# A change to a kernel

A Trainium2 kernel in Tile. Each change is traced through the code before it is run; then its result is given, and at the end why.

## The inputs

From the reference program:

~~~python
D_MODEL = 1024
BATCH = 1
SEQ = 512
DEPTH = 2
M_HEADS = 4
M_HEAD_DIM = 128
M_WIDTH = M_HEADS * M_HEAD_DIM
M_CONV = 4
M_CHUNK = 128
M_INIT = -1e30
ROPE_DIM = 64
ROPE_THETA = 10000.0
S_HEADS = 8
S_HEAD_DIM = ROPE_DIM
S_WIDTH = S_HEADS * S_HEAD_DIM
S_KV_RANK = 256
IDX_HEADS = 4
IDX_DIM = ROPE_DIM
IDX_TOPK_MAX = 256
S_QBLOCK = 64
DA_HEADS = 4
DA_HEAD_DIM = ROPE_DIM
DA_V_DIM = 2 * DA_HEAD_DIM
DA_WIDTH = DA_HEADS * DA_V_DIM
DA_QBLOCK = 128
N_BRANCH = 3
BRANCH_WIDTH = 512
FF_DIM = ((8 * D_MODEL + 3 * 256 - 1) // (3 * 256)) * 256
EPS = 1e-6
_SEG_SIZES = (
    2 * M_WIDTH,
    M_WIDTH,
    M_WIDTH,
    2 * M_HEADS,
    S_WIDTH,
    S_KV_RANK,
    IDX_HEADS * IDX_DIM,
    IDX_DIM,
    IDX_HEADS,
    2 * DA_HEADS * DA_HEAD_DIM,
    2 * DA_HEADS * DA_HEAD_DIM,
    DA_WIDTH,
    N_BRANCH * D_MODEL,
)
IN_COLS = sum(_SEG_SIZES)
EXPAND = 2
D_INNER = EXPAND * D_MODEL
NEG = -1e30
A_WIDTH = D_INNER // 2
POOL_SIZES = (2, 4, 8, 16)
B_GROUPS = 4
def setup_inputs(seed=0):
    out = dict(first_inputs(seed))
    for name, value in second_inputs(seed + 1).items():
        if name != "x":
            out[name + "_2"] = value
    return out
def setup_inputs(seed=0):
    import zlib
    import numpy as np
    out = dict(_drawn_inputs(seed))
    spreads = {}
    factors = {'b_gate': 6.873,
     'mlstm_conv_b': 3.14,
     'mlstm_norm_g': 5.177,
     'dsa_kv_norm_g': 8.0,
     'dsa_q_norm_g': 8.0,
     'dsa_k_norm_g': 8.0,
     'diff_q_norm_g': 4.37,
     'diff_k_norm_g': 4.245,
     'diff_lambda': 4.205,
     'diff_out_norm_g': 3.55,
     'even_norm_2': 7.877,
     'even_pool_scale_2': 8.0,
     'even_bs_2': 8.0,
     'odd_norm_2': 8.0}
    for name, (base, spread) in spreads.items():
        noise = np.random.default_rng([zlib.crc32(name.encode()), seed]).standard_normal(out[name].shape)
        drawn = base * np.exp(spread * noise) if base else spread * noise
        out[name] = __import__('jax').numpy.asarray(drawn.astype(out[name].dtype))
    for name, factor in factors.items():
        out[name] = (out[name] * factor).astype(out[name].dtype)
    return out
~~~

## The kernel

This version passes the check below. Parts that the changes do not touch are left out, as marked.

~~~python
import math
from contextlib import ExitStack
import concourse.bass as bass
import concourse.tile as tile
from concourse import mybir
from concourse._compat import with_exitstack
from concourse.masks import make_identity
FT = mybir.dt.float32
FR = mybir.dt.float32r
AF = mybir.ActivationFunctionType
OP = mybir.AluOpType
AX = mybir.AxisListType
P = 128
D = 1024
T = 512
NT = T // P
KD = D // P
# ... lines 18 to 21 left out
C_MQK, C_MV, C_MO, C_IF, C_SQ, C_CKV, C_IK, C_DQ, C_DK, C_DV, C_G = (
    0, 1024, 1536, 2048, 2056, 2568, 3080, 3148, 3660, 4172, 4684)
SLOTS = 8
NDIL = 3
DILS = (1, 4, 16)
POOLS = (2, 4, 8, 16)
class Net:
    def __init__(self, ctx, tc, ins, out, dumps=None):
        self.tc, self.nc, self.ins, self.out = tc, tc.nc, ins, out
        self.dumps = dumps or {}
        self.n = 0
        pool = lambda name, **kw: ctx.enter_context(tc.tile_pool(name=name, bufs=1, **kw))
        self.cp = pool("cp")
        self.wp = pool("wp")
        self.sp = pool("sp")
        self.tp = pool("tp")
        self.pp = pool("pp", space=bass.MemoryType.PSUM)
        self.dp = pool("dp", space=bass.MemoryType.DRAM)
    def tile(self, pool, shape, tag, bufs, dt=FT):
# ... lines 41 to 51 stand in the diff
        return self.tile(self.tp, (P, n), "small", 40)
    def ps(self, tag="g", shape=(P, T)):
        return self.tile(self.pp, shape, tag, {"g": 4, "s": 2, "t": 2}[tag])
    def dump(self, name, ap):
        if name in self.dumps:
# ... lines 57 to 63 stand in the diff
            lo = self.tile(self.wp, (P, a, b), "wlo", 4, FR)
            f = lambda t: t.rearrange("p a b -> p (a b)")
# ... lines 66 to 68 left out
    def units(self, w, r0, nk, c0, n):
        step = max(1, 1024 // n)
        out = []
        for k in range(0, nk, step):
            kn = min(step, nk - k)
            src = w[r0 + k * P:r0 + (k + kn) * P, c0:c0 + n].rearrange("(k p) n -> p k n", p=P)
            hi, lo = self.unit(src, kn, n)
            out += [(hi[:, j, :], lo[:, j, :]) for j in range(kn)]
        return out
    def gemm(self, x, w, n, evac, side, tail):
        nc = self.nc
        nk = len(w)
        no = NT if side == "A" else n // P
        wide = n if side == "A" else T
        ps = [self.ps("g") for _ in range(no)]
        def step(k, o):
            xh, xl = x[k]
            wh, wl = w[k]
            s = slice(o * P, (o + 1) * P)
            if side == "A":
                ops = ((xh[:, s], wh), (xh[:, s], wl), (xl[:, s], wh))
            else:
                ops = ((wh[:, s], xh), (wh[:, s], xl), (wl[:, s], xh))
            for j, (a, b) in enumerate(ops):
                nc.tensor.matmul(ps[o][:, :wide], a, b, start=(k == 0 and j == 0), stop=(k == nk - 1 and j == 2))
        for k in range(nk - tail):
            for o in range(no):
                step(k, o)
# ... lines 97 to 103 stand in the diff
    def rstd(self, ss, n, count):
        nc = self.nc
        ms = self.small(n)
        nc.vector.tensor_scalar(ms, ss, 1.0 / count, EPS, op0=OP.mult, op1=OP.add)
        r = self.small(n)
# ... lines 109 to 120 stand in the diff
    def transpose4(self, srcs):
        tr = self.ps("t")
        for j, s in enumerate(srcs):
            self.nc.tensor.transpose(tr[:, j * P:(j + 1) * P], s, self.ident)
        return tr
    def setup(self):
        nc, ins = self.nc, self.ins
        cp = self.cp
# ... lines 129 to 132 left out
        self.xd = [ins["x"][0, i * P:(i + 1) * P, :] for i in range(NT)]
# ... lines 134 to 140 stand in the diff
        self.xT = [(self.xh[:, k, :], self.xl[:, k, :]) for k in range(KD)]
        self.master = cp.tile([P, T], FT, name="master")
        nc.gpsimd.memset(self.master, 0.0)
        self.tri = self.master[:, 3 * P:]
        nc.gpsimd.affine_select(self.tri, self.tri, pattern=[[-1, P]], compare_op=OP.is_ge, fill=NEG,
                                base=0, channel_multiplier=1)
# ... lines 147 to 152 left out
        self.last = cp.tile([P, P], FT, name="last")
        nc.gpsimd.memset(self.last, 0.0)
        nc.gpsimd.affine_select(self.last, self.last, pattern=[[0, P]], compare_op=OP.not_equal, fill=1.0,
# ... lines 156 to 163 stand in the diff
        xn = [self.tmp(), self.tmp()]
        ss = self.small(2)
# ... lines 166 to 174 left out
    def norm(self, g1d):
        gb = self.s4((P, D))
        self.bcast_load(gb, g1d)
        for i in range(NT):
            xn = self.normed(i, gb)
            for hf in range(2):
                tr = self.transpose4([xn[hf][:, j * P:(j + 1) * P] for j in range(4)])
                tr3 = tr.rearrange("p (k t) -> p k t", t=P)
                ks, ts = slice(hf * 4, hf * 4 + 4), slice(i * P, (i + 1) * P)
                self.split(self.xh[:, ks, ts], self.xl[:, ks, ts], tr3)
    @staticmethod
    def swapped(ap3):
# ... lines 187 to 210 stand in the diff
        self.bcast_load(g, g1d)
        nc.vector.tensor_mul(c, self.rc, g[:, None, :].to_broadcast([P, NT, 64]))
        for a, b in ((0, 32), (32, 0)):
# ... lines 214 to 221 stand in the diff
    def scores(self, ps, w, q, k, ts):
        nc = self.nc
        nc.tensor.matmul(ps[:, :w], q[0][:, ts], k[0][:, :w], start=True, stop=False)
        nc.tensor.matmul(ps[:, :w], q[0][:, ts], k[1][:, :w], start=False, stop=False)
# ... lines 226 to 232 stand in the diff
        return s
    def probs_T(self, p, w, dst):
        nc = self.nc
        tr = self.ps("t")
        for j in range(w // P):
            nc.tensor.transpose(tr[:, j * P:(j + 1) * P], p[:, j * P:(j + 1) * P], self.ident)
# ... lines 239 to 245 stand in the diff
            for h in range(4):
                ps = self.ps("s")
# ... lines 248 to 254 stand in the diff
                else:
                    nc.vector.scalar_tensor_tensor(wk, r[:, :w], iw[:, i, h:h + 1], wk, op0=OP.mult, op1=OP.add)
# ... lines 257 to 302 stand in the diff
                pr = []
                for c in range(2):
                    hp = slice(c * 64, c * 64 + 64)
# ... lines 306 to 309 left out
                r = self.small(2)
                nc.vector.reciprocal(r, tot)
# ... lines 312 to 322 stand in the diff
                ss = self.small(1)
                nc.scalar.activation(sq, y[:, i, :], AF.Square, accum_out=ss)
# ... lines 325 to 328 left out
    def lam(self, lam2d, li):
# ... lines 330 to 337 left out
        nc.vector.reduce_sum(s, pr, axis=AX.X)
        nc.scalar.activation(s, s, AF.Exp)
        out = self.tile(self.tp, (P, 1), "lamn", 1)
# ... lines 341 to 347 stand in the diff
        nc.scalar.copy(z[:, 3:3 + T], ps)
        y = self.tmp()
        nc.vector.tensor_scalar(y, z[:, 0:T], cw[:, 0, j:j + 1], cb[:, j:j + 1], op0=OP.mult, op1=OP.add)
        for a in range(1, 4):
# ... lines 352 to 358 stand in the diff
        S = (P, NT, 4)
# ... lines 360 to 362 left out
        nc.scalar.activation(e, a, AF.Exp, scale=-1.0)
# ... lines 364 to 374 left out
        ps = self.ps("t")
        nc.tensor.matmul(ps[:, :16], self.upto, lf.rearrange("p a b -> p (a b)"), start=True, stop=True)
        b = self.tile(self.tp, S, "gb2", 2)
        c = self.tile(self.tp, S, "gb2", 2)
# ... lines 379 to 385 stand in the diff
        nc.vector.memset(mp, NEG)
        C = None
# ... lines 388 to 399 stand in the diff
            nc.vector.reduce_max(mm[:, 0:4], dm, axis=AX.X)
# ... lines 401 to 412 left out
            nc.vector.tensor_scalar(e[:, 12:16], mm[:, 4:8], -1.0, None, op0=OP.mult)
# ... lines 414 to 438 stand in the diff
                    nc.vector.tensor_add(den[:, h:h + 1], den[:, h:h + 1], it[:, P:P + 1])
                else:
# ... lines 441 to 449 stand in the diff
                    else:
                        nc.vector.scalar_tensor_tensor(newC[:, h, :], C[:, h, :], e[:, 4 + h:5 + h], cp[:, :P + 1],
                                                       op0=OP.mult, op1=OP.add)
                sq = self.tile(self.tp, (P, P), "sq", 2)
# ... lines 454 to 462 left out
            r = self.rstd(ss, 4, P)
# ... lines 464 to 470 stand in the diff
            for pr in range(2):
                hi, lo = yT.pairs[pr]
                self.split(hi[:, :, ts], lo[:, :, ts], tr3[:, pr * 2:pr * 2 + 2, :])
    def chunks(self, n):
        out = Chunks()
        for a in range(0, n, 2):
            w = min(2, n - a)
            hi, lo = self.s4((P, w, T), FR), self.s4((P, w, T), FR)
# ... lines 479 to 497 stand in the diff
        w = ins["w_in"][li]
        self.norm(ins["norm_mix_g"][li])
        cgs, sgs = self.lay((P, 4, NT, 64)), self.lay((P, 4, NT, 64))
        cs = {n: self.rope_gains(ins[f"{n}_norm_g"][li], cgs[:, j], sgs[:, j])
              for j, n in enumerate(("dsa_q", "dsa_k", "diff_q", "diff_k"))}
        gkv = self.tile(self.tp, (P, 256), "gkv", 1)
        self.bcast_load(gkv, ins["dsa_kv_norm_g"][li])
        gout = self.tile(self.tp, (P, P), "gout", 1)
        self.bcast_load(gout, ins["diff_out_norm_g"][li])
        lamn, keep = self.lam(ins["diff_lambda"][li], li)
        nc.vector.tensor_scalar(gout, gout, keep, None, op0=OP.mult)
        gm2 = self.tile(self.tp, (P, T), "gm2", 1)
        self.bcast_load(gm2, ins["mlstm_norm_g"][li].rearrange("h d -> (h d)"))
        nc.vector.tensor_scalar(gm2, gm2, 0.5, None, op0=OP.mult)
        ifb = self.tile(self.tp, (P, 8), "ifb", 1)
        self.bcast_load(ifb, ins["mlstm_gate_b"][li])
        bg = self.tile(self.tp, (P, 24), "bg", 1)
        self.columns(ins["b_gate"][li].rearrange("(j p) -> j p", p=P), 24, bg)
        nc.vector.tensor_scalar(bg, bg, 0.5, None, op0=OP.mult)
        cw = self.tile(self.tp, (P, 4, 8), "cw", 1)
        self.columns(ins["mlstm_conv_w"][li].rearrange("a (j p) -> (a j) p", p=P), 32, cw.rearrange("p a j -> p (a j)"))
        cb = self.tile(self.tp, (P, 8), "cb", 1)
        self.columns(ins["mlstm_conv_b"][li].rearrange("(j p) -> j p", p=P), 8, cb)
        ckvT = self.chunks(2)
        iqs = [self.s4((P, 2, T), FR) for _ in range(2)]
        ck_hi, ck_lo = ckvT.pairs[0]
        def evac(i, ps):
            ts = slice(i * P, (i + 1) * P)
            sq = self.tmp()
            ss = self.small(1)
            nc.scalar.activation(sq[:, :256], ps[:, :256], AF.Square, accum_out=ss)
            r = self.rstd(ss, 1, 256)
            nat = self.tmp((P, 4, P))
            nc.vector.scalar_tensor_tensor(nat[:, 0:2, :].rearrange("p a b -> p (a b)"), ps[:, :256], r, gkv,
                                           op0=OP.mult, op1=OP.mult)
            self.rope(nat[:, 2:4, :].rearrange("p a (b d) -> p (a b) d", d=64),
                      ps[:, 256:].rearrange("p (h d) -> p h d", d=64), self.rc[:, i, :], self.rs[:, i, :], 4)
            tr = self.transpose4([nat[:, j, :] for j in range(4)]).rearrange("p (a t) -> p a t", t=P)
            self.split(ck_hi[:, :, ts], ck_lo[:, :, ts], tr[:, 0:2, :])
            for pr in range(2):
                self.split(iqs[pr][:, 0, ts], iqs[pr][:, 1, ts], tr[:, 2 + pr, :])
        self.gemm(self.xT, self.units(w, 0, KD, C_CKV, T), T, evac, "A", KD)
        iks = self.s4((P, 2, T), FR)
        iw = self.tile(self.tp, (P, NT, 4), "iw", 1)
        gt = self.tile(self.tp, (P, NT, 8), "gt", 1)
        uw = self.tile(self.wp, (P, KD, 76), "wraw", 2)
        nc.sync.dma_start(uw[:, :, 0:68], w[:, C_IK:C_IK + 68].rearrange("(k p) n -> p k n", p=P))
        nc.sync.dma_start(uw[:, :, 68:76], w[:, C_IF:C_IF + 8].rearrange("(k p) n -> p k n", p=P))
        uh = self.tile(self.wp, (P, KD, 76), "whi", 4, FR)
        ul = self.tile(self.wp, (P, KD, 76), "wlo", 4, FR)
        self.split(uh, ul, uw)
        def evac(i, ps):
            ts = slice(i * P, (i + 1) * P)
            nat = self.tmp((P, 2, 64))
            self.rope(nat[:, 0:1, :], ps[:, None, 0:64], self.rc[:, i, :], self.rs[:, i, :], 1)
            nc.vector.tensor_copy(nat[:, 1, :], nat[:, 0, :])
            nc.vector.tensor_scalar(iw[:, i, :], ps[:, 64:68], 0.0625, None, op0=OP.mult)
            nc.vector.tensor_add(gt[:, i, :], ps[:, 68:76], ifb)
            tr = self.ps("t")
            nc.tensor.transpose(tr[:, :P], nat.rearrange("p a b -> p (a b)"), self.ident)
# ... lines 558 to 630 stand in the diff
                sg = [None] * gn
                def evac_g(o, ps):
                    th = self.tmp()
# ... lines 634 to 636 left out
                def evac_u(o, ps):
                    nc.vector.tensor_mul(sg[o], sg[o], ps)
                    self.split(*hT[g0 + o], sg[o])
# ... lines 640 to 646 stand in the diff
        out = self.chunks(KD) if last else None
        for g in range(2):
            th = [None] * 4
            def evac_g(o, ps):
                th[o] = self.tmp()
                j = br * KD + g * 4 + o
                nc.scalar.activation(th[o], ps, AF.Tanh, bias=bg[:, j:j + 1], scale=0.5)
            def evac_b(o, ps):
                j = g * 4 + o
                first = self.acc[j] is None
                if first:
                    if j % 2 == 0:
                        self.acct = self.s4()
                    self.acc[j] = self.acct[:, j % 2, :]
                t = self.acc[j] if first else th[o]
                nc.vector.scalar_tensor_tensor(t, th[o], 1.0, ps, op0=OP.add, op1=OP.mult)
                if not first:
                    nc.vector.tensor_add(self.acc[j], self.acc[j], t)
                if last:
                    self.split(*out[j], self.acc[j])
            self.gemm(self.xT, self.units(ins["w_in"][li], 0, KD, C_G + br * D + g * T, T), T, evac_g, "B", 4)
            self.gemm(y, self.units(ins["w_branch"][li, br], 0, 4, g * T, T), T, evac_b, "B", 4)
        return out
    def even(self):
        nc, ins = self.nc, self.ins
        w = ins["even_w_in_2"][0]
        self.norm(ins["even_norm_2"][0])
        A = D
        v = [self.s4((P, A)) for _ in range(NT)]
        for half in range(2):
            def evac(i, ps):
                nc.scalar.copy(v[i][:, half * T:(half + 1) * T], ps)
# ... lines 679 to 685 stand in the diff
        bsb = self.lay((P, 4, P))
        self.bcast_load(bsb.rearrange("p g t -> p (g t)"), ins["even_bs_2"][0].rearrange("g t -> (g t)"))
        psc = self.tile(self.tp, (P, 8), "cb", 1)
        self.columns(ins["even_pool_scale_2"][0].rearrange("(j p) -> j p", p=P), 8, psc)
        inv = self.tile(self.tp, (P, 4, 16), "cw", 1)
# ... lines 691 to 695 left out
        for g in range(2):
            um = [None] * 4
            def evac_u(o, ps):
# ... lines 699 to 705 left out
                nc.vector.tensor_add(um[o].rearrange("p (n t) -> p n t", t=P), mx.rearrange("p (n t) -> p n t", t=P),
# ... lines 707 to 719 stand in the diff
            sg = [None] * 4
            def evac_a(o, ps):
                grp = g * 2 + o // 2
                win = POOLS[grp]
                pad = 16
                a = self.tile(self.tp, (P, T + pad), "pad", 2)
                nc.vector.memset(a[:, :pad], 0.0)
# ... lines 727 to 733 stand in the diff
                    cur, st = nx, st * 2
# ... lines 735 to 756 left out
    def odd(self):
        nc, ins = self.nc, self.ins
        w = ins["odd_w_in_2"][0]
# ... lines 760 to 771 stand in the diff
                c = slice(offs[g], offs[g + 1] if g < 2 else None)
                nc.vector.tensor_scalar(bias[:, c], dist[:, c], -slope / scale, None, op0=OP.mult)
            qk = [[None] * 3, [None] * 3]
            for part in range(2):
                st = [self.s4((P, 2, T), FR) for _ in range(NDIL)]
                def evac(o, ps):
# ... lines 778 to 785 stand in the diff
            sg = self.tmp()
            def evac_gc(o, ps):
# ... lines 788 to 794 stand in the diff
                ss = []
                for g in range(NDIL):
                    j0 = max(0, i - 1) if g == 0 else 0
                    wd = (i + 1 - j0) * P
                    bs = bias[:, (256 - wd if g == 0 else offs[g] + T - wd):(256 if g == 0 else offs[g] + T)]
# ... lines 800 to 816 stand in the diff
                                         start=(g == 0 and j == 0), stop=(g == 2 and j == wd // P - 1))
                t1 = self.small(1)
                nc.vector.reduce_sum(t1, tot, axis=AX.X)
                nc.vector.reciprocal(t1, t1)
# ... lines 821 to 828 stand in the diff
                     cw[:, 0:3, :].rearrange("p a j -> p (a j)"))
        y = self.chunks(8)
        for g in range(2):
# ... lines 832 to 835 left out
            def evac_x(o, ps):
                z = self.tile(self.tp, (P, T + 16), "pad", 2)
# ... lines 838 to 842 left out
                for a in range(1, 3):
                    nc.vector.scalar_tensor_tensor(t, z[:, a:a + T], cw[:, a, j:j + 1], t, op0=OP.mult, op1=OP.add)
# ... lines 845 to 851 stand in the diff
                self.split(*y[g * 4 + o], t)
# ... lines 853 to 856 left out
    def slot_units(self, w, part, sl):
        out = []
        for k in range(0, KD, 2):
            c0 = part * NDIL * D + sl * P
# ... lines 861 to 867 stand in the diff
                hi = self.tile(self.wp, (P, 2, 3 * P), "whi", 4, FR)
# ... lines 869 to 883 left out
class Chunks(list):
# ... lines 885 to 896 stand in the diff
    net.setup()
    for li in range(2):
# ... lines 899 to 914 left out
    dist = [np.where((d0 >= 0) & (d0 <= 128), d0, far)]
# ... lines 916 to 927 left out
def kernel(**inputs):
# ... lines 929 to 934 left out
    arrays, ins = {}, {}
    for n, a in given.items():
        arrays[f"in_{n}_dram"] = a
        ins[n] = nc.dram_tensor(f"in_{n}_dram", a.shape, mybir.dt.from_np(a.dtype), kind="ExternalInput").ap()
# ... lines 939 to 943 left out
~~~

## The check

Each version is built for the chip and then run in the instruction-level simulator with its race detector on. The run must end, and the outputs must be finite and agree with the reference within bounds. A version can fail by a data race, a semaphore race, a deadlock, NaN or inf, wrong values, a read of memory that it has not written, or a refusal by the build. The simulator fills memory that was never written with NaN and refuses most reads of bytes that still belong to an earlier tile. Tile gives a tile its slot at its first write; tiles of one tag take their slots in the order in which the code first writes them, while other ready work may be reordered; a deadlock over slots is found when the kernel is built. The race detector takes semaphore waits and drains, with what follows from them, as order. Queue order serves between TensorE's matmuls and transposes, except in the row-tile case below; on another engine it does not order a compute instruction's write after an earlier compute instruction's read, whatever the distance. It also counts as data races, when nothing orders them, two engines on one PSUM bank and 32-partition quadrant, reads included; two matmuls from different row tiles of one tiling mode into one bank and quadrant; and two Pool instructions in which different Q7 cores both read or both write the same 16 partitions, the cores being counted from each operand's start partition. A wait on an engine's compute instruction covers its earlier compute instructions. Most reads of SBUF or PSUM bytes last written under another tensor's name are refused, padding included.

## Change 1, to the kernel above

~~~diff
--- before.py
+++ after.py
@@ -41,11 +41,17 @@
         self.n += 1
         return pool.tile(list(shape), dt, name=f"{tag}_{self.n}", tag=tag, bufs=bufs)
     def s4(self, shape=(P, 2, T), dt=FT):
-        return self.tile(self.sp, shape, "s4", 18, dt)
+        return self.tile(self.sp, shape, "s4", 12, dt)
     def tmp(self, shape=(P, T), dt=FT):
-        return self.tile(self.tp, shape, "tmp", 6, dt)
-    def att(self, shape=(P, T), dt=FT):
-        return self.tile(self.tp, shape, "att", 6, dt)
+        return self.tile(self.tp, shape, "tmp", 7, dt)
+    def att(self, tag, shape=(P, T)):
+        return self.tile(self.tp, shape, f"a{tag}", {"s": 6, "pt": 3, "y": 2}[tag])
+    def ld(self, src, shape=(P, NT, P)):
+        t = self.tile(self.tp, shape, "ld", 5)
+        self.nc.scalar.dma_start(t, src)
+        return t
+    def scratch(self):
+        return self.tile(self.dp, (NT, P, T), "scr", 10)
     def lay(self, shape):
         return self.tile(self.cp, shape, "lay", 2)
     def small(self, n):
@@ -57,7 +63,7 @@
             self.nc.sync.dma_start(self.dumps[name], ap)
     def unit(self, src, a, b):
         nc = self.nc
-        with self.tc.high_priority(offset=400):
+        with self.tc.high_priority(offset=200000):
             raw = self.tile(self.wp, (P, a, b), "wraw", 2)
             nc.sync.dma_start(raw, src)
             hi = self.tile(self.wp, (P, a, b), "whi", 4, FR)
@@ -97,7 +103,8 @@
         for o in range(no):
             for k in range(max(0, nk - tail), nk):
                 step(k, o)
-            evac(o, ps[o])
+            with self.tc.high_priority(offset=100000):
+                evac(o, ps[o])
     def split(self, hi, lo, src):
         self.nc.scalar.activation(hi, src, AF.Copy)
         self.nc.vector.tensor_sub(lo, src, hi.bitcast(FT))
@@ -109,12 +116,12 @@
         nc.gpsimd.tensor_tensor(r, ms, self.nhalf[:, :n], op=OP.pow)
         return r
     def bcast_load(self, dst, src1d):
-        self.nc.gpsimd.dma_start(dst, bass.AP(tensor=src1d.tensor, offset=src1d.offset,
+        self.nc.sync.dma_start(dst, bass.AP(tensor=src1d.tensor, offset=src1d.offset,
                                               ap=[[0, P]] + [list(q) for q in src1d.ap]))
     def columns(self, src2d, rows, dst):
         nc = self.nc
         t = self.tmp((P, P))
-        nc.gpsimd.dma_start(t[:rows, :], src2d)
+        nc.sync.dma_start(t[:rows, :], src2d)
         tr = self.ps("t")
         nc.tensor.transpose(tr[:, :rows], t[:rows, :], self.ident[:rows, :rows])
         nc.vector.tensor_copy(dst, tr[:, :rows])
@@ -134,7 +141,7 @@
         self.x = []
         for i in range(NT):
             t = self.s4((P, D))
-            nc.scalar.dma_start(t, self.xd[i])
+            nc.sync.dma_start(t, self.xd[i])
             self.x.append(t)
         self.xh = cp.tile([P, KD, T], FR, name="xh")
         self.xl = cp.tile([P, KD, T], FR, name="xl")
@@ -156,8 +163,8 @@
                                 base=-(P - 1), channel_multiplier=1)
         self.rc = cp.tile([P, NT, 64], FT, name="rc")
         self.rs = cp.tile([P, NT, 64], FT, name="rs")
-        nc.gpsimd.dma_start(self.rc, ins["rope_c"].rearrange("(i p) d -> p i d", p=P))
-        nc.gpsimd.dma_start(self.rs, ins["rope_s"].rearrange("(i p) d -> p i d", p=P))
+        nc.sync.dma_start(self.rc, ins["rope_c"].rearrange("(i p) d -> p i d", p=P))
+        nc.sync.dma_start(self.rs, ins["rope_s"].rearrange("(i p) d -> p i d", p=P))
     def normed(self, i, gb):
         nc = self.nc
         x = self.x[i]
@@ -187,24 +194,24 @@
         v = ap3.rearrange("p h (t d) -> p h t d", t=2)
         return bass.AP(tensor=v.tensor, offset=v.offset + 32,
                        ap=[list(q) for q in v.ap][:2] + [[-32, 2], [1, 32]])
-    def rope(self, out3, z3, c2, s2, h):
-        nc = self.nc
-        t1 = self.tmp((P, h, 64))
-        t2 = self.tmp((P, h, 64))
-        nc.vector.tensor_mul(t1, z3, c2[:, None, :].to_broadcast([P, h, 64]))
+    def rope(self, out3, z3, c2, s2, h, t2=None):
+        nc = self.nc
+        t2 = self.tmp((P, h, 64)) if t2 is None else t2
         s4 = s2.rearrange("p (o t d) -> p o t d", o=1, t=2).to_broadcast([P, h, 2, 32])
         nc.vector.tensor_mul(t2.rearrange("p h (t d) -> p h t d", t=2), self.swapped(z3), s4)
-        nc.vector.tensor_add(out3, t1, t2)
-    def head_norm_rope(self, ps, out3, c2, s2):
-        nc = self.nc
-        sq = self.tmp()
+        nc.vector.tensor_mul(out3, z3, c2[:, None, :].to_broadcast([P, h, 64]))
+        nc.vector.tensor_add(out3, out3, t2)
+    def head_norm_rope(self, ps, c2, s2):
+        nc = self.nc
+        h3 = lambda t: t.rearrange("p (h d) -> p h d", d=64)
+        sq, zn = self.tmp(), self.tmp()
         nc.scalar.activation(sq, ps, AF.Square)
         ss = self.small(8)
-        nc.vector.reduce_sum(ss, sq.rearrange("p (h d) -> p h d", d=64), axis=AX.X)
+        nc.vector.reduce_sum(ss, h3(sq), axis=AX.X)
         r = self.rstd(ss, 8, 64)
-        zn = self.tmp((P, 8, 64))
-        nc.vector.tensor_mul(zn, ps.rearrange("p (h d) -> p h d", d=64), r[:, :, None].to_broadcast([P, 8, 64]))
-        self.rope(out3, zn, c2, s2, 8)
+        nc.vector.tensor_mul(h3(zn), h3(ps), r[:, :, None].to_broadcast([P, 8, 64]))
+        self.rope(h3(zn), h3(zn), c2, s2, 8, h3(sq))
+        return zn
     def rope_gains(self, g1d, c, s):
         nc = self.nc
         g = self.tile(self.tp, (P, 64), "g64", 2)
@@ -214,8 +221,11 @@
             nc.vector.tensor_mul(s[:, :, a:a + 32], self.rs[:, :, a:a + 32],
                                  g[:, None, b:b + 32].to_broadcast([P, NT, 32]))
         return c, s
-    def pair_stack(self, nat, pair):
-        tr = self.transpose4([nat[i].rearrange("p h d -> p (h d)")[:, pair * P:(pair + 1) * P] for i in range(NT)])
+    def pair_load(self, scr, pair):
+        return self.ld(scr[:, :, pair * P:(pair + 1) * P].rearrange("i p c -> p i c"))
+    def pair_stack(self, scr, pair):
+        nat = self.pair_load(scr, pair)
+        tr = self.transpose4([nat[:, i, :] for i in range(NT)])
         st = self.s4(dt=FR)
         self.split(st[:, 0, :], st[:, 1, :], tr)
         return st
@@ -226,7 +236,7 @@
         nc.tensor.matmul(ps[:, :w], q[1][:, ts], k[0][:, :w], start=False, stop=True)
     def softmax(self, ps, w, bias, scale, total):
         nc = self.nc
-        s = self.att()
+        s = self.att("s")
         m = self.small(1)
         nc.vector.tensor_tensor_reduce(s[:, :w], ps[:, :w], bias, -scale, BIG, op0=OP.add, op1=OP.min, accum_out=m)
         nc.scalar.activation(s[:, :w], s[:, :w], AF.Exp, bias=m, scale=-1.0, accum_out=total)
@@ -239,7 +249,7 @@
         nc.scalar.copy(dst[:, :w], tr[:, :w])
     def indexer(self, iq, ik, iw):
         nc = self.nc
-        bias = [self.tri]
+        out = []
         for i in range(1, NT):
             w = (i + 1) * P
             wk = self.tile(self.tp, (P, w), "tk", 3)
@@ -248,7 +258,7 @@
                 pr, hp = h // 2, slice((h % 2) * 64, (h % 2) * 64 + 64)
                 self.scores(ps, w, [iq[pr][hp, a, :] for a in range(2)], [ik[hp, a, :] for a in range(2)],
                             slice(i * P, (i + 1) * P))
-                r = self.att()
+                r = self.att("s")
                 nc.scalar.activation(r[:, :w], ps[:, :w], AF.Relu)
                 if h == 0:
                     nc.vector.tensor_scalar(wk, r[:, :w], iw[:, i, 0:1], 0.0, op0=OP.mult, op1=OP.add)
@@ -257,46 +267,49 @@
             dg = wk[:, i * P:w]
             nc.gpsimd.affine_select(dg, dg, pattern=[[-1, P]], compare_op=OP.is_ge, fill=-BIG,
                                     base=0, channel_multiplier=1)
+            out.append(wk)
+        return out
+    def topk(self, score):
+        nc = self.nc
+        for wk in score:
             for _ in range(16):
                 m8 = self.small(8)
                 nc.vector.max(m8, wk)
                 nc.vector.match_replace(wk, m8, wk, -3.4e38)
             nc.vector.tensor_scalar(wk, wk, -3.35e38, NEG, op0=OP.is_gt, op1=OP.mult)
-            bias.append(wk)
-        return bias
+        return [self.tri] + score
     def dsa(self, q, k, v, bias, yT):
         nc = self.nc
         for pair in range(4):
             qs, ks = self.pair_stack(q, pair), self.pair_stack(k, pair)
-            y = self.att((P, NT, P))
+            vn = self.pair_load(v, pair)
+            y = self.att("y", (P, NT, P))
             for i in range(NT):
                 w = (i + 1) * P
-                tot = self.small(2)
-                yp = self.ps("s")
                 for c in range(2):
                     hp = slice(c * 64, c * 64 + 64)
                     ps = self.ps("s")
                     self.scores(ps, w, [qs[hp, a, :] for a in range(2)], [ks[hp, a, :] for a in range(2)],
                                 slice(i * P, (i + 1) * P))
-                    p = self.softmax(ps, w, bias[i], 0.125, tot[:, c:c + 1])
-                    pt = self.att()
+                    tot = self.small(1)
+                    p = self.softmax(ps, w, bias[i], 0.125, tot)
+                    pt = self.att("pt")
                     self.probs_T(p, w, pt)
-                    h = pair * 2 + c
+                    yp = self.ps("t")
                     for j in range(i + 1):
-                        nc.tensor.matmul(yp[:, c * 64:c * 64 + 64], pt[:, j * P:(j + 1) * P], v[j][:, h, :],
+                        nc.tensor.matmul(yp[:, :64], pt[:, j * P:(j + 1) * P], vn[:, j, hp],
                                          start=(j == 0), stop=(j == i))
-                r = self.small(2)
-                nc.vector.reciprocal(r, tot)
-                nc.vector.tensor_mul(y[:, i, :].rearrange("p (c d) -> p c d", d=64),
-                                     yp[:, :P].rearrange("p (c d) -> p c d", d=64),
-                                     r[:, :, None].to_broadcast([P, 2, 64]))
+                    r = self.small(1)
+                    nc.vector.reciprocal(r, tot)
+                    nc.scalar.activation(y[:, i, hp], yp[:, :64], AF.Copy, scale=r)
             tr = self.transpose4([y[:, i, :] for i in range(NT)])
             self.split(yT[pair][0], yT[pair][1], tr)
     def diff(self, q, k, v, lamn, gout, yT):
         nc = self.nc
         for h in range(4):
             qs, ks = self.pair_stack(q, h), self.pair_stack(k, h)
-            y = self.att((P, NT, P))
+            vn = self.pair_load(v, h)
+            y = self.att("y", (P, NT, P))
             for i in range(NT):
                 w = (i + 1) * P
                 tot = self.small(2)
@@ -312,11 +325,11 @@
                 kap = self.small(1)
                 nc.vector.tensor_scalar(kap, r[:, 1:2], tot[:, 0:1], lamn, op0=OP.mult, op1=OP.mult)
                 nc.vector.scalar_tensor_tensor(pr[0][:, :w], pr[1][:, :w], kap, pr[0][:, :w], op0=OP.mult, op1=OP.add)
-                pt = self.att()
+                pt = self.att("pt")
                 self.probs_T(pr[0], w, pt)
-                yp = self.ps("s")
+                yp = self.ps("t")
                 for j in range(i + 1):
-                    nc.tensor.matmul(yp[:, :P], pt[:, j * P:(j + 1) * P], v[j][:, h * P:(h + 1) * P],
+                    nc.tensor.matmul(yp[:, :P], pt[:, j * P:(j + 1) * P], vn[:, j, :],
                                      start=(j == 0), stop=(j == i))
                 nc.scalar.activation(y[:, i, :], yp[:, :P], AF.Copy, scale=r[:, 0:1])
                 sq = self.tile(self.tp, (P, P), "sq", 2)
@@ -341,7 +354,7 @@
         nc.vector.tensor_sub(out, s[:, 1:2], s[:, 0:1])
         nc.vector.tensor_scalar(out, out, -init, None, op0=OP.add)
         return out, 1.0 - init
-    def conv_silu(self, ps, cw, cb, j, dst):
+    def conv_silu(self, ps, cw, cb, j):
         nc = self.nc
         z = self.tile(self.tp, (P, T + 16), "pad", 2)
         nc.vector.memset(z[:, :3], 0.0)
@@ -352,7 +365,8 @@
             nc.vector.scalar_tensor_tensor(y, z[:, a:a + T], cw[:, a, j:j + 1], y, op0=OP.mult, op1=OP.add)
         th = self.tmp()
         nc.scalar.activation(th, y, AF.Tanh, scale=0.5)
-        nc.vector.scalar_tensor_tensor(dst, th, 1.0, y, op0=OP.add, op1=OP.mult)
+        nc.vector.scalar_tensor_tensor(th, th, 1.0, y, op0=OP.add, op1=OP.mult)
+        return th
     def gates_if(self, gt):
         nc = self.nc
         f = gt[:, :, 4:8]
@@ -379,7 +393,7 @@
         nc.vector.tensor_copy(b, ps[:, :16].rearrange("p (a b) -> p a b", b=4))
         nc.vector.tensor_sub(c, gt[:, :, 0:4], b)
         return c, b
-    def mlstm(self, q, k, kn, v, og, c, b, yT):
+    def mlstm(self, q, k, v, og, c, b, yT):
         nc = self.nc
         dh = P ** -0.5
         mp = self.small(4)
@@ -388,12 +402,19 @@
         for n in range(NT):
             ts = slice(n * P, (n + 1) * P)
             cn, bn = c[:, n, :], b[:, n, :]
-            dg = self.att((P, 4, P))
+            qn, kT = (self.ld(a[:, :, ts].rearrange("h p t -> p h t")) for a in (q, k))
+            vn = self.ld(v[n], (P, T))
+            on = self.ld(og[n], (P, T))
+            if n < NT - 1:
+                tr = self.transpose4([kT[:, h, :] for h in range(4)])
+                kn = self.att("s", (P, 4, P))
+                nc.scalar.copy(kn.rearrange("p h d -> p (h d)"), tr)
+            dg = self.att("pt", (P, 4, P))
             nc.vector.tensor_mul(dg, self.ident[:, None, :].to_broadcast([P, 4, P]),
                                  cn[:, :, None].to_broadcast([P, 4, P]))
             cb = self.ps("s")
             nc.tensor.matmul(cb, self.ones, dg.rearrange("p h s -> p (h s)"), start=True, stop=True)
-            dm = self.att((P, 4, P))
+            dm = self.att("s", (P, 4, P))
             nc.vector.tensor_add(dm, cb.rearrange("p (h s) -> p h s", s=P),
                                  self.tri[:, None, :].to_broadcast([P, 4, P]))
             mm = self.small(8)
@@ -414,25 +435,25 @@
             nc.scalar.activation(e, e, AF.Exp)
             den = self.small(4)
             ss = self.small(4)
-            y = self.att((P, 4, P))
+            y = self.att("y", (P, 4, P))
             for h in range(4):
                 nc.scalar.activation(dm[:, h, :], dm[:, h, :], AF.Exp, bias=nm[:, h:h + 1])
                 sp = self.ps("s")
-                nc.tensor.matmul(sp[:, :P], q[:, h, ts], k[:, h, ts], start=True, stop=True)
+                nc.tensor.matmul(sp[:, :P], qn[:, h, :], kT[:, h, :], start=True, stop=True)
                 nc.vector.scalar_tensor_tensor(dm[:, h, :], sp[:, :P], 0.25 * dh, dm[:, h, :], op0=OP.mult, op1=OP.mult,
                                                accum_out=den[:, h:h + 1])
             tr = self.transpose4([dm[:, h, :] for h in range(4)])
-            wt = self.att()
+            wt = self.att("pt")
             nc.scalar.copy(wt, tr)
             if n < NT - 1:
-                newC = self.tile(self.tp, (P, 4, P + 1), "tk", 3)
+                newC = self.tile(self.tp, (P, 4, P + 1), "mc", 2)
             for h in range(4):
                 hs = slice(h * P, (h + 1) * P)
                 num = self.ps("s")
-                nc.tensor.matmul(num[:, :P], wt[:, hs], v[n][:, hs], start=True, stop=True)
+                nc.tensor.matmul(num[:, :P], wt[:, hs], vn[:, hs], start=True, stop=True)
                 if n > 0:
                     qc = self.ps("s")
-                    nc.tensor.matmul(qc[:, :P + 1], q[:, h, ts], C[:, h, :], start=True, stop=True)
+                    nc.tensor.matmul(qc[:, :P + 1], qn[:, h, :], C[:, h, :], start=True, stop=True)
                     it = self.tile(self.tp, (P, P + 1), "inter", 2)
                     nc.scalar.activation(it, qc[:, :P + 1], AF.Copy, scale=e[:, 8 + h:9 + h])
                     nc.vector.tensor_add(y[:, h, :], num[:, :P], it[:, :P])
@@ -441,9 +462,9 @@
                     nc.vector.tensor_copy(y[:, h, :], num[:, :P])
                 if n < NT - 1:
                     kw = self.tile(self.tp, (P, P), "kw", 2)
-                    nc.vector.tensor_scalar(kw, kn[h][:, n, :], e[:, h:h + 1], 0.25 * dh, op0=OP.mult, op1=OP.mult)
+                    nc.vector.tensor_scalar(kw, kn[:, h, :], e[:, h:h + 1], 0.25 * dh, op0=OP.mult, op1=OP.mult)
                     cp = self.ps("t")
-                    nc.tensor.matmul(cp[:, :P], kw, v[n][:, hs], start=True, stop=True)
+                    nc.tensor.matmul(cp[:, :P], kw, vn[:, hs], start=True, stop=True)
                     nc.tensor.matmul(cp[:, P:P + 1], kw, self.ones[:, 0:1], start=True, stop=True)
                     if n == 0:
                         nc.vector.tensor_copy(newC[:, h, :], cp[:, :P + 1])
@@ -464,7 +485,7 @@
             f = self.small(4)
             nc.vector.tensor_mul(f, r, rd)
             for h in range(4):
-                nc.vector.scalar_tensor_tensor(y[:, h, :], y[:, h, :], f[:, h:h + 1], og[n][:, h * P:(h + 1) * P],
+                nc.vector.scalar_tensor_tensor(y[:, h, :], y[:, h, :], f[:, h:h + 1], on[:, h * P:(h + 1) * P],
                                                op0=OP.mult, op1=OP.mult)
             tr = self.transpose4([y[:, h, :] for h in range(4)])
             tr3 = tr.rearrange("p (h t) -> p h t", t=P)
@@ -479,19 +500,19 @@
             out.pairs.append((hi, lo))
             out += [(hi[:, j, :], lo[:, j, :]) for j in range(w)]
         return out
-    def project(self, src, w, r0, scale):
+    def project(self, src, w, r0, scale, keep=True):
         nc = self.nc
         n = len(src)
         old = self.xd
         self.xd = [self.tile(self.dp, (P, D), "xd", 8) for _ in range(NT)]
-        self.x = [self.s4((P, D)) for _ in range(NT)]
+        self.x = [self.s4((P, D)) for _ in range(NT)] if keep else None
         for half in range(2):
             c = slice(half * T, (half + 1) * T)
             def evac(i, ps):
-                t = self.x[i][:, c]
-                nc.scalar.dma_start(t, old[i][:, c])
+                t = self.x[i][:, c] if keep else self.tmp()
+                nc.sync.dma_start(t, old[i][:, c])
                 nc.vector.scalar_tensor_tensor(t, ps, scale, t, op0=OP.mult, op1=OP.add)
-                nc.scalar.dma_start(self.xd[i][:, c], t)
+                nc.sync.dma_start(self.xd[i][:, c], t)
             self.gemm(src, self.units(w, r0, n, half * T, T), T, evac, "A", 4)
     def layer(self, li):
         nc, ins = self.nc, self.ins
@@ -558,73 +579,68 @@
             self.split(iks[:, 0, ts], iks[:, 1, ts], tr[:, :P])
         self.gemm(self.xT, [(uh[:, k, :], ul[:, k, :]) for k in range(KD)], 76, evac, "A", KD)
         def heads(name):
-            nat = [self.s4((P, 2, 8, 64)) for _ in range(2)]
-            nat = [nat[i // 2][:, i % 2] for i in range(NT)]
+            scr = self.scratch()
             def evac(i, ps):
-                self.head_norm_rope(ps, nat[i], cs[name][0][:, i, :], cs[name][1][:, i, :])
-            return nat, evac
+                nc.sync.dma_start(scr[i], self.head_norm_rope(ps, cs[name][0][:, i, :], cs[name][1][:, i, :]))
+            return scr, evac
         def plain():
-            nat = [self.s4((P, 2, T)) for _ in range(2)]
-            nat = [nat[i // 2][:, i % 2] for i in range(NT)]
+            scr = self.scratch()
             def evac(i, ps):
-                nc.scalar.copy(nat[i], ps)
-            return nat, evac
-        q, ev = heads("dsa_q")
-        self.gemm(self.xT, self.units(w, 0, KD, C_SQ, T), T, ev, "A", 4)
-        bias = self.indexer(iqs, iks, iw)
+                nat = self.tmp()
+                nc.scalar.copy(nat, ps)
+                nc.sync.dma_start(scr[i], nat)
+            return scr, evac
+        def convs(part):
+            scr = self.scratch()
+            def evac(o, ps):
+                nc.sync.dma_start(scr[o], self.conv_silu(ps, cw, cb, part * 4 + o))
+            return scr, evac
+        def out_gate():
+            scr = self.scratch()
+            def evac(i, ps):
+                og = self.tmp()
+                nc.scalar.activation(og, ps, AF.Tanh, scale=0.5)
+                nc.vector.scalar_tensor_tensor(og, og, 1.0, gm2, op0=OP.add, op1=OP.mult)
+                nc.sync.dma_start(scr[i], og)
+            return scr, evac
+        def segment(col, made, side="A"):
+            scr, ev = made
+            self.gemm(self.xT, self.units(w, 0, KD, col, T), T, ev, side, 4)
+            return scr
         wkv = ins["dsa_w_kv_up"][li]
-        k, ev = heads("dsa_k")
+        score = self.indexer(iqs, iks, iw)
+        dq = segment(C_DQ, heads("diff_q"))
+        sk, ev = heads("dsa_k")
         self.gemm(ckvT, self.units(wkv, 0, 2, 0, T), T, ev, "A", 2)
-        v, ev = plain()
+        sv, ev = plain()
         self.gemm(ckvT, self.units(wkv, 0, 2, T, T), T, ev, "A", 2)
-        v = [t.rearrange("p (h d) -> p h d", d=64) for t in v]
-        self.acc = [None] * KD
-        yb = self.chunks(4)
-        self.dsa(q, k, v, bias, yb)
-        self.dump(f"yb{li}", yb.pairs[0][0].bitcast(FT))
-        q, ev = heads("diff_q")
-        self.gemm(self.xT, self.units(w, 0, KD, C_DQ, T), T, ev, "A", 4)
-        k, ev = heads("diff_k")
-        self.gemm(self.xT, self.units(w, 0, KD, C_DK, T), T, ev, "A", 4)
-        v, ev = plain()
-        self.gemm(self.xT, self.units(w, 0, KD, C_DV, T), T, ev, "A", 4)
-        self.branch(li, 1, yb, bg)
+        dk = segment(C_DK, heads("diff_k"))
+        dv = segment(C_DV, plain())
         yc = self.chunks(4)
-        self.diff(q, k, v, lamn, gout, yc)
+        self.diff(dq, dk, dv, lamn, gout, yc)
         self.dump(f"yc{li}", yc.pairs[0][0].bitcast(FT))
-        mq = [self.s4((P, 2, T)) for _ in range(2)]
-        mk = [self.s4((P, 2, T)) for _ in range(2)]
-        kn = [self.s4((P, 2, NT, P)) for _ in range(2)]
-        def evac_qk(part):
-            def evac(o, ps):
-                dst = (mq, mk)[part][o // 2][:, o % 2, :]
-                self.conv_silu(ps, cw, cb, part * 4 + o, dst)
-                if part:
-                    tr = self.transpose4([dst[:, n * P:(n + 1) * P] for n in range(NT)])
-                    nc.scalar.copy(kn[o // 2][:, o % 2].rearrange("p a b -> p (a b)"), tr)
-            return evac
-        self.gemm(self.xT, self.units(w, 0, KD, C_MQK, T), T, evac_qk(0), "B", 4)
-        self.gemm(self.xT, self.units(w, 0, KD, C_MQK + T, T), T, evac_qk(1), "B", 4)
-        v, ev = plain()
-        self.gemm(self.xT, self.units(w, 0, KD, C_MV, T), T, ev, "A", 4)
-        og = [self.s4((P, 2, T)) for _ in range(2)]
-        og = [og[i // 2][:, i % 2] for i in range(NT)]
-        def evac(i, ps):
-            nc.scalar.activation(og[i], ps, AF.Tanh, scale=0.5)
-            nc.vector.scalar_tensor_tensor(og[i], og[i], 1.0, gm2, op0=OP.add, op1=OP.mult)
-        self.gemm(self.xT, self.units(w, 0, KD, C_MO, T), T, evac, "A", 4)
-        self.branch(li, 2, yc, bg)
+        mq = segment(C_MQK, convs(0), "B")
+        mk = segment(C_MQK + T, convs(1), "B")
+        mv = segment(C_MV, plain())
+        og = segment(C_MO, out_gate())
         ya = self.chunks(4)
         c, b = self.gates_if(gt)
-        sel = lambda t, h: t[h // 2][:, h % 2, :]
-        self.mlstm(HeadSel(mq), HeadSel(mk), [kn[h // 2][:, h % 2] for h in range(4)], v, og, c, b, ya)
+        self.mlstm(mq, mk, mv, og, c, b, ya)
         self.dump(f"ya{li}", ya.pairs[0][0].bitcast(FT))
-        mT = self.branch(li, 0, ya, bg, last=True)
+        sq = segment(C_SQ, heads("dsa_q"))
+        self.acc = [None] * KD
+        bias = self.topk(score)
+        self.branch(li, 2, yc, bg)
+        yb = self.chunks(4)
+        self.dsa(sq, sk, sv, bias, yb)
+        self.dump(f"yb{li}", yb.pairs[0][0].bitcast(FT))
+        self.branch(li, 0, ya, bg)
+        mT = self.branch(li, 1, yb, bg, last=True)
         self.project(mT, ins["w_out"][li], 0, 0.5)
         self.dump(f"xm{li}", self.x[0])
         self.norm(ins["norm_ffn_g"][li])
         wg, wd = ins["w_gate_up"][li], ins["w_down"][li]
-        for f0, fn in ((0, 12), (12, 10)):
+        for f0, fn in ((0, 8), (8, 8), (16, 6)):
             hT = self.chunks(fn)
             for g0 in range(0, fn, 4):
                 gn = min(4, fn - g0)
@@ -640,7 +656,7 @@
                 col = (f0 + g0) * P
                 self.gemm(self.xT, self.units(wg, 0, KD, col, gn * P), gn * P, evac_g, "B", 8 if g0 == f0 == 0 else 4)
                 self.gemm(self.xT, self.units(wg, 0, KD, FF + col, gn * P), gn * P, evac_u, "B", 4)
-            self.project(hT, wd, f0 * P, 0.5)
+            self.project(hT, wd, f0 * P, 0.5, keep=f0 == 16)
         self.dump(f"x{li}", self.x[0])
     def branch(self, li, br, y, bg, last=False):
         nc, ins = self.nc, self.ins
@@ -679,7 +695,7 @@
             self.gemm(self.xT, self.units(w, 0, KD, 3 * A + half * T, T), T, evac, "A", KD if half == 0 else 4)
         wst = self.lay((P, 4, P))
         wsr = self.tmp((P, 4, P))
-        nc.gpsimd.dma_start(wsr, ins["even_ws_2"][0].rearrange("g t s -> t g s"))
+        nc.sync.dma_start(wsr, ins["even_ws_2"][0].rearrange("g t s -> t g s"))
         nc.gpsimd.affine_select(wsr, wsr, pattern=[[0, 4], [-1, P]], compare_op=OP.is_ge, fill=0.0,
                                 base=0, channel_multiplier=1)
         nc.scalar.copy(wst.rearrange("p g t -> p (g t)"), self.transpose4([wsr[:, g, :] for g in range(4)]))
@@ -707,13 +723,13 @@
                                      bsb[:, grp:grp + 1, :].to_broadcast([P, NT, P]))
                 nc.vector.tensor_mul(um[o], um[o], ps)
             def evac_g(o, ps):
-                t = self.att()
+                t = self.att("s")
                 silu2(t, ps)
                 nc.vector.tensor_mul(t, t, um[o])
                 self.split(*y[g * 4 + o], t)
             self.gemm(self.xT, self.units(w, 0, KD, 2 * A + g * T, T), T, evac_u, "B", 4)
             self.gemm(self.xT, self.units(w, 0, KD, 4 * A + g * T, T), T, evac_g, "B", 4)
-        self.project(y, ins["even_w_out_2"][0], D, 0.5)
+        self.project(y, ins["even_w_out_2"][0], D, 0.5, keep=False)
         y = self.chunks(8)
         for g in range(2):
             pooled = self.chunks(4)
@@ -727,7 +743,7 @@
                 nc.scalar.copy(a[:, pad:], ps)
                 cur, st = a, 1
                 while st < win:
-                    nx = self.att((P, T + pad))
+                    nx = self.tmp((P, T + pad))
                     if 2 * st < win:
                         nc.vector.memset(nx[:, :pad], 0.0)
                     nc.vector.tensor_add(nx[:, pad:], cur[:, pad:], cur[:, pad - st:pad - st + T])
@@ -760,12 +776,13 @@
         self.norm(ins["odd_norm_2"][0])
         scale = P ** -0.5
         dist = self.lay((P, 256 + 2 * T))
-        nc.gpsimd.dma_start(dist, ins["dist"])
+        nc.sync.dma_start(dist, ins["dist"])
         o1 = 3 * NDIL * D
         wo = ins["odd_w_out_2"][0]
-        y = self.chunks(8)
         offs = (0, 256, 256 + T)
         for sl in range(SLOTS):
+            if sl % 4 == 0:
+                y = self.chunks(4)
             bias = self.lay((P, 256 + 2 * T))
             for g in range(NDIL):
                 slope = float(2.0 ** (-8.0 * (g * SLOTS + sl + 1) / (NDIL * SLOTS)))
@@ -778,8 +795,7 @@
                     self.split(st[o][:, 0, :], st[o][:, 1, :], ps)
                     qk[part][o] = st[o]
                 self.gemm(self.xT, self.slot_units(w, part, sl), 3 * P, evac, "B", 8 if sl == part == 0 else 4)
-            v = [self.s4((P, 2, 3, P)) for _ in range(2)]
-            v = [v[i // 2][:, i % 2] for i in range(NT)]
+            v = [self.tile(self.tp, (P, NDIL, P), "ld", 5) for _ in range(NT)]
             def evac_v(i, ps):
                 nc.scalar.copy(v[i].rearrange("p g d -> p (g d)"), ps[:, :3 * P])
             self.gemm(self.xT, self.slot_units(w, 2, sl), 3 * P, evac_v, "A", 4)
@@ -788,7 +804,7 @@
                 nc.scalar.activation(sg, ps, AF.Tanh, scale=0.5)
                 nc.vector.scalar_tensor_tensor(sg, sg, 1.0, ps, op0=OP.add, op1=OP.mult)
             self.gemm(self.xT, self.units(w, 0, KD, o1 + sl * P, P), P, evac_gc, "B", 4)
-            yn = self.att((P, NT, P))
+            yn = self.att("y", (P, NT, P))
             for i in range(NT):
                 ts = slice(i * P, (i + 1) * P)
                 mins = self.small(3)
@@ -800,17 +816,17 @@
                     ps = self.ps("s")
                     kk = [qk[1][g][:, a, j0 * P:] for a in range(2)]
                     self.scores(ps, wd, [qk[0][g][:, a, :] for a in range(2)], kk, ts)
-                    s = self.att()
+                    s = self.att("s")
                     nc.vector.tensor_tensor_reduce(s[:, :wd], ps[:, :wd], bs, -scale, BIG, op0=OP.add, op1=OP.min,
                                                    accum_out=mins[:, g:g + 1])
                     ss.append((s, wd, j0))
                 m = self.small(1)
                 nc.vector.tensor_reduce(m, mins, axis=AX.X, op=OP.min)
                 tot = self.small(3)
-                yp = self.ps("s")
+                yp = self.ps("t")
                 for g, (s, wd, j0) in enumerate(ss):
                     nc.scalar.activation(s[:, :wd], s[:, :wd], AF.Exp, bias=m, scale=-1.0, accum_out=tot[:, g:g + 1])
-                    pt = self.att()
+                    pt = self.att("pt")
                     self.probs_T(s, wd, pt)
                     for j in range(wd // P):
                         nc.tensor.matmul(yp[:, :P], pt[:, j * P:(j + 1) * P], v[j0 + j][:, g, :],
@@ -821,8 +837,9 @@
                 nc.scalar.activation(yn[:, i, :], yp[:, :P], AF.Copy, scale=t1)
             tr = self.transpose4([yn[:, i, :] for i in range(NT)])
             nc.vector.tensor_mul(sg, sg, tr)
-            self.split(*y[sl], sg)
-        self.project(y, wo, 0, 0.5)
+            self.split(*y[sl % 4], sg)
+            if sl % 4 == 3:
+                self.project(y, wo, (sl - 3) * P, 0.5, keep=False)
         o2 = o1 + D
         cw = self.tile(self.tp, (P, 4, 8), "cw", 1)
         self.columns(ins["odd_conv_w_2"][0].rearrange("a (j p) -> (a j) p", p=P), 24,
@@ -845,7 +862,7 @@
             def evac_b(o, ps):
                 nc.vector.tensor_mul(ct[o], ct[o], ps)
             def evac_g(o, ps):
-                t = self.att()
+                t = self.att("s")
                 nc.scalar.activation(t, ps, AF.Tanh, scale=0.5)
                 nc.vector.scalar_tensor_tensor(t, t, 1.0, ps, op0=OP.add, op1=OP.mult)
                 nc.vector.tensor_mul(t, t, ct[o])
@@ -861,7 +878,7 @@
             src = w[k * P:(k + 2) * P, part * NDIL * D:(part + 1) * NDIL * D]
             src = src.rearrange("(k p) (g c) -> p k g c", p=P, c=D)[:, :, :, sl * P:(sl + 1) * P]
             nc = self.nc
-            with self.tc.high_priority(offset=400):
+            with self.tc.high_priority(offset=200000):
                 raw = self.tile(self.wp, (P, 2, 3, P), "wraw", 2)
                 for kk in range(2):
                     nc.sync.dma_start(raw[:, kk], src[:, kk])
@@ -885,12 +902,6 @@
     def __init__(self):
         super().__init__()
         self.pairs = []
-class HeadSel:
-    def __init__(self, tiles):
-        self.tiles = tiles
-    def __getitem__(self, ix):
-        _, h, ts = ix
-        return self.tiles[h // 2][:, h % 2, ts]
 @with_exitstack
 def network(ctx: ExitStack, tc: tile.TileContext, ins, out, dumps=None):
     net = Net(ctx, tc, ins, out, dumps)
~~~

### Trace

1. Hunks in order.
- Tags: `s4` 18→12; `tmp` 6→7; `att` becomes `as` 6, `apt` 3, `ay` 2; new `ld` 5 (loads issued on scalar); new DRAM tag `scr` 10.
- `unit`/`slot_units` offset 200000; `evac` under offset 100000.
- Broadcast, column, rope, x, ws and dist loads move to sync.
- `rope` works in place; `head_norm_rope` returns `zn`; `pair_stack` reads from DRAM.
- `indexer` and `topk` split; `dsa`/`diff` take `yp` from PSUM tag `t`.
- `mlstm` loads q, k, v, og; `newC` uses `mc` 2; `kn` is transposed locally.
- `project(keep)`; `layer` is reordered; FFN runs in 8/8/6.
- `even`: `nx` from `tmp`. `odd`: y in two halves, v in `ld`. `HeadSel` is removed.

2. Do 12 `s4` slots suffice through the layer? Setup and norm: x 4 + gb 1. Then ckvT 2, iqs 2, iks 1 = 5. After `sv`, ckvT is free. `diff`: yc 4, with qs and ks 2 per head and room for the next pair. `mlstm`: yc 4 + ya 4 = 8. `self.branch(li, 2, yc, bg)` adds `acct` at j = 0, 2, 4, 6: 4 more, 12 exactly.

3. `dsa`: yc is freed, leaving ya 4 + acc 4. Pair 0: qs, ks → 10, yb hi/lo → 12. Pair 1: the old qs and ks are free; 12. Pair 2 the same, after which yb's second hi/lo take their places: ya 4 + acc 4 + yb 4 = 12. Pair 3 needs two more. Only `self.branch(li, 0, ya, bg)`, later in the code, can free ya. Deadlock?

4. What does branch 0 need? PSUM `g`, `tmp` for `th`, `wraw`/`whi`/`wlo`, and existing acc tiles; `last` is false, so no new `s4`. `dsa` uses `as`, `apt`, `ay`, `ld`, `small` and PSUM `s`, `t`. No tag is shared except `s4`, where branch 0 makes no first write. Its data, ya and acc after branch 2, do not depend on `dsa`. It is therefore ready work that may be placed ahead of pair 3, and its end frees 4 slots. No cycle; the margin rests on reordering.

5. Branch 1, last: yb 4 + acc 4. g=0 adds `out` tiles 4, reaching 12 at most, and frees two acc tiles: 10. g=1, j=4: 12; after j=5: 11; j=6 needs two, with one free. yb is read last by o=3's matmuls, which write their own `ps[3]` and do not need evac 2. They can run, and then yb frees. `project(mT)` with keep: 8 + 4 = 12.

6. Rest of `s4`. FFN: hT 8, then the next hT waits only on project matmuls; last 6 + 4. `even`: v 4 + y 8 = 12; second half y 8 + pooled 4 = 12; project 8 + 4. `odd`: y 4 + q/k stacks 6 = 10; final y 8 + x 4. All within 12.

7. Other tags. `mlstm` holds 4 `ld` of 5, and the next trip waits on earlier reads only. `odd` holds 4 `v`. `mc`: newC0 is last read at n=1, before newC2 at n=2. `tk`: three scores live until `dsa`, and `mlstm` no longer takes that tag. `scr`: dq, sk, sv, dk, dv, mq, mk, mv, og, sq = 10. `tmp`: th or um hold 4; `nx` holds 2 at a time, 6 of 7. Parts of `even` are left out.

8. PSUM: 4+2+2 = 8 banks. `odd` holds `yp` in `t` across the last two of three `probs_T`, each taking the other `t` bank: 2 of 2. The first `tr` is written before `yp`, so code order gives no inversion. `mlstm`'s `kn` transpose and `cp` use `t` briefly.

9. SBUF space. Change: −6·4096 = −24576; tmp 7·2112 − 6·2048 = +2496; att 11·2048 − 6·2112 = +9856; ld +10240; mc 2·2080 = +4160; tk 3·(2048−2080) = −96. Net +2080 B. Does the rest leave that? Knowable parts: cp about 49184, s4 49152, wp 40960, and tp about 72400 with `small` at 64 B. The sum is about 211700 against about 208 KiB. The `lam` and `gates_if` tiles are left out, so the total cannot be closed. The remainder is about 1.2 KiB: a risk, not a finding.

10. In-place rope: `t2` takes `swapped(z3)` before `tensor_mul(out3, z3, ...)` overwrites z3. `sq` has already been reduced by `reduce_sum`. These same-engine hazards get semaphores from Tile. For ckv, z3 is PSUM and out3 is `nat`, disjoint.

11. Layouts. `convs` writes `scr[o]` as [channel, time]; `a[:, :, ts].rearrange("h p t -> p h t")` gives qn[:, h, :] as [d, t], matching q[:, h, ts]. `kn` is the transpose, [t, d]. `v[n]`, `og[n]` are [P, T]. `pair_load` yields [t, i, c]; `vn[:, j, hp]` equals head 2·pair+c. Every scr slice is written before its load.

12. `project(keep=False)`: t is loaded whole from `old[i]`, updated and stored. `self.x = None` is never read: each following norm comes after a keep project, the FFN by `keep=f0 == 16`, `even` by its second project in a left-out line. Row offsets (sl−3)·P = 0 and 512 match `y[sl % 4]`. FFN 16+6 = 22 chunks = 2816 columns.

13. DMA engine moves: all plain fp32, no cast, legal on sync and scalar. Per the Trainium skill's DMA page, same-queue DMAs are not ordered; the scr write and its load are ordered by the semaphores Tile derives from the DRAM tile. The row tiles of `scores` (partitions 0 and 64) land in separate `s` tiles.

14. Weighing. No certain fault is found. The riskiest access is `dsa` pair 3's qs/ks at 12 of 12 slots, closed by `self.branch(li, 0, ya, bg)` making no `s4` tile. Next comes the tight SBUF total. The forecast is a pass, with deadlock and a space refusal as the remaining chances.

Verdict before the run: it passes the check (chance of passing: 73 in 100).

### Result

The version passed the check.

## Why change 1 passed

A near version deadlocked:

~~~text
DeadlockException: Deadlock detected!
Tile pad_5363_24726 (needed by I-24727, InstMemset from kernel.py::853) is waiting for a slot of tag 'pad' of pool 'tp' (bufs=2); all of that tag's slots are held by pad_5361_24690, pad_5362_24708.
Tile s4_5158_23672 (needed by I-23767, InstActivation from kernel.py::109) is waiting for a slot of tag 's4' of pool 'sp' (bufs=12); all of that tag's slots are held by s4_4206_19228, s4_4207_19229, s4_4208_19230, s4_4209_19231, s4_4210_19232, s4_4211_19233, s4_4212_19234, s4_4213_19235, s4_5139_23559, s4_5140_23560, s4_5141_23561, s4_5157_23671.
[cut]
~~~

From that version to this one:

~~~diff
--- before.py
+++ after.py
@@ -780,7 +780,8 @@
         o1 = 3 * NDIL * D
         wo = ins["odd_w_out_2"][0]
-        y = self.chunks(8)
         offs = (0, 256, 256 + T)
         for sl in range(SLOTS):
+            if sl % 4 == 0:
+                y = self.chunks(4)
             bias = self.lay((P, 256 + 2 * T))
             for g in range(NDIL):
@@ -837,6 +838,7 @@
             tr = self.transpose4([yn[:, i, :] for i in range(NT)])
             nc.vector.tensor_mul(sg, sg, tr)
-            self.split(*y[sl], sg)
-        self.project(y, wo, 0, 0.5, keep=False)
+            self.split(*y[sl % 4], sg)
+            if sl % 4 == 3:
+                self.project(y, wo, (sl - 3) * P, 0.5, keep=False)
         o2 = o1 + D
         cw = self.tile(self.tp, (P, 4, 8), "cw", 1)
~~~

The decider is tag `s4`, cut to 12 slots. In `odd`, each slot trip writes six stacks (`st`, three for q and three for k) while `y` stays live until its project.

In the near version `y = self.chunks(8)` is eight tiles, each pair taking slots only at its first write by `self.split`. Slots 0 to 6 therefore fit, the last pair being written at the end of slot 6. Slot 7 then needs 8 + 6 = 14.

The message fits. s4_4206 to s4_4213 are the eight `y` tiles, s4_5139 to s4_5141 the q stacks and s4_5157 the first k stack. s4_5158, the second, finds no slot. The 15 names between s4_5141 and s4_5157 are q's 12 unit tiles and three PSUM tiles. `y` could be released only by a project after the loop, which needs slot 7's result. The pad_5363 line likely shows later convolution work blocked behind this.

The passing version makes `y = self.chunks(4)` when `sl % 4 == 0` and projects at `sl % 4 == 3`, so a half needs 4 + 6 = 10. `keep=False` adds no `s4` tile, because `t` comes from `tmp`.

The slot counts come from the code. That a slot is given at first write and that a slot cycle is found when the kernel is built are the builder's stated rules; the message names the holders.

On a chip. No chip run of this version is shown, and a pass in the simulator leaves that open.

The trace in hindsight. The forecast was right. Step 6 decided it: `odd` at "y 4 + q/k stacks 6 = 10" of 12, the count the near run confirms from the other side (8 + 6 = 14). Step 14 ranked `dsa` pair 3 as riskiest; the pass settles that doubt and step 9's space doubt, whose total of 211700 rested on estimates and left-out tiles. Step 7's `tmp` count in `even` and step 12's second `even` project rested partly on left-out lines.

To carry over. When a slot count is cut and a loop first writes its output's parts trip by trip for a consumer after the loop, count live tiles on the last trip too, not only the first: the output takes its slots gradually, and all stay held until that consumer. Check that count against the slots each trip's temporaries need.
